# A change to a kernel

A Trainium2 kernel in raw Bass. Each change is traced through the code before it is run; then its result is given, and at the end why.

## The inputs

From the reference program:

~~~python
D_MODEL = 1024
BATCH = 1
SEQ = 512
DEPTH = 1
HEAD_DIM = 64
DIFF_HEADS = 4
DIFF_VDIM = 2 * HEAD_DIM
DIFF_WIDTH = DIFF_HEADS * DIFF_VDIM
DIL_HEADS = 4
DIL_WIDTH = DIL_HEADS * HEAD_DIM
DIL_WINDOWS = (128, 512, 2048)
DIL_DILATIONS = (1, 4, 16)
DIL_NKEYS = DIL_WINDOWS[0] // DIL_DILATIONS[0] + 1
MEM_HEADS = 4
MEM_WIDTH = MEM_HEADS * HEAD_DIM
N_MEM = 256
D_MIX = DIFF_WIDTH + DIL_WIDTH + MEM_WIDTH
C_DIFF_Q = 0
C_DIFF_K = C_DIFF_Q + DIFF_WIDTH
C_DIFF_V = C_DIFF_K + DIFF_WIDTH
C_DIL_Q = C_DIFF_V + DIFF_WIDTH
C_DIL_K = C_DIL_Q + DIL_WIDTH
C_DIL_V = C_DIL_K + DIL_WIDTH
C_MEM_Q = C_DIL_V + DIL_WIDTH
D_IN = C_MEM_Q + MEM_WIDTH
Q_BLOCK = 128
DIL_Q_BLOCK = 64
N_EXPERTS = 32
TOP_K = 4
D_FF = D_MODEL
SWIGLU_ALPHA = 1.702
SWIGLU_LIMIT = 7.0
MOE_BLOCK = 256
NORM_EPS = 1e-5
kernel_name = "hymba_diff_dilated_mem_moe_block"
_drawn_inputs = setup_inputs
def setup_inputs(seed: int = 0) -> dict:
    key = jax.random.key(seed)
    ks = jax.random.split(key, 18)
    f32 = jnp.float32
    def nrm(k, shape, scale):
        return jax.random.normal(k, shape, f32) * scale
    return {
        "x": nrm(ks[0], (BATCH, SEQ, D_MODEL), 1.0),
        "mem": nrm(ks[1], (BATCH, N_MEM, D_MODEL), 1.0),
        "attn_norm_g": 1.0 + nrm(ks[2], (DEPTH, D_MODEL), 0.02),
        "mem_norm_g": 1.0 + nrm(ks[3], (DEPTH, D_MODEL), 0.02),
        "w_in": nrm(ks[4], (DEPTH, D_MODEL, D_IN), D_MODEL ** -0.5),
        "diff_lambda_qk": nrm(ks[5], (DEPTH, 4, HEAD_DIM), 0.1),
        "diff_subln_g": 1.0 + nrm(ks[6], (DEPTH, DIFF_VDIM), 0.02),
        "w_mem_kv": nrm(ks[7], (DEPTH, D_MODEL, 2 * MEM_WIDTH), D_MODEL ** -0.5),
        "w_out": nrm(ks[8], (DEPTH, D_MIX, D_MODEL), D_MIX ** -0.5),
        "ffn_norm_g": 1.0 + nrm(ks[9], (DEPTH, D_MODEL), 0.02),
        "w_router": nrm(ks[10], (DEPTH, D_MODEL, N_EXPERTS), D_MODEL ** -0.5),
        "b_router": nrm(ks[11], (DEPTH, N_EXPERTS), 0.01),
        "w_gate_up": nrm(ks[12], (DEPTH, N_EXPERTS, D_MODEL, 2 * D_FF), D_MODEL ** -0.5),
        "b_gate_up": nrm(ks[13], (DEPTH, N_EXPERTS, 2 * D_FF), 0.01),
        "w_down": nrm(ks[14], (DEPTH, N_EXPERTS, D_FF, D_MODEL), D_FF ** -0.5),
        "b_down": nrm(ks[15], (DEPTH, N_EXPERTS, D_MODEL), 0.01),
        "final_norm_g": 1.0 + nrm(ks[16], (D_MODEL,), 0.02),
    }
def setup_inputs(seed=0):
    import zlib
    import numpy as np
    out = dict(_drawn_inputs(seed))
    spreads = {}
    factors = {'mem_norm_g': 6.366,
     'b_gate_up': 23.871,
     'b_down': 27.567,
     'final_norm_g': 8.171,
     'diff_lambda_qk': 3.029,
     'diff_subln_g': 6.07,
     'ffn_norm_g': 3.053,
     'b_router': 4.22}
    for name, (base, spread) in spreads.items():
        noise = np.random.default_rng([zlib.crc32(name.encode()), seed]).standard_normal(out[name].shape)
        drawn = base * np.exp(spread * noise) if base else spread * noise
        out[name] = __import__('jax').numpy.asarray(drawn.astype(out[name].dtype))
    for name, factor in factors.items():
        out[name] = (out[name] * factor).astype(out[name].dtype)
    return out
~~~

## The kernel

This version passes the check below. Parts that the changes do not touch are left out, as marked.

~~~python
import math
from contextlib import ExitStack
import numpy as np
import concourse.bass as bass
from concourse import mybir
F32 = mybir.dt.float32
F32R = mybir.dt.float32r
I32 = mybir.dt.int32
U32 = mybir.dt.uint32
ALU = mybir.AluOpType
ACT = mybir.ActivationFunctionType
AX_X = mybir.AxisListType.X
P = 128
D = 1024
KT = D // P
S = 512
NT = S // P
MEM = 256
DH = 64
HEADS = 4
DIL = ((128, 1), (512, 4), (2048, 16))
E = 32
# ... lines 23 to 28 left out
SCALE = DH ** -0.5
NEG = -1e30
UC = 512
HALF = KT // 2 * UC
# ... lines 33 to 35 left out
ROWS = S + P
# ... lines 37 to 41 left out
def position_tables():
    p = np.arange(P)[:, None]
    dist = p - (np.arange(S)[None, :] - (S - P))
    slopes = [2.0 ** (-8.0 * (i + 1) / 8) for i in range(8)]
    out = np.full((8, P, S), NEG, np.float32)
    for h in range(HEADS):
# ... lines 48 to 50 left out
        out[HEADS + h] = np.where(count > 0, term, NEG)
    return out.astype(np.float32)
def constants():
# ... lines 54 to 57 left out
    c[:, C_ONES:C_ONES + P] = 1.0
    c[:, C_IOTA:C_IOTA + P] = p[None, :]
    for t in range(NT):
        c[:, C_TOK + t] = t * P + p + 1
    c[:, C_IDLE] = S + p + 1
# ... lines 63 to 73 stand in the diff
                final_norm_g, const, postab, out):
    x_rows = x.rearrange("b (t p) d -> p (b t) d", p=P)
    mem_rows = mem.rearrange("b (t p) d -> p (b t) d", p=P)
    out_rows = out.rearrange("b (t p) d -> p (b t) d", p=P)
    h_dram = nc.dram_tensor("normed_rows", (S, D), F32).ap()
# ... lines 79 to 85 left out
    with ExitStack() as ctx:
        def sb(name, shape, dt):
            return ctx.enter_context(nc.sbuf_tensor(name, shape, dt))
        def sem(name):
            return ctx.enter_context(nc.semaphore(name))
        raw = sb("raw", [P, 6, HALF], F32)
        w_hi = sb("w_hi", [P, 4, HALF], F32R)
        w_lo = sb("w_lo", [P, 4, HALF], F32R)
        R = sb("turned", [P, 2 * KT * S], F32R)
        F = sb("arena", [P, 15360], F32)
# ... lines 96 to 102 stand in the diff
        tri = cst[:, C_TRI:C_TRI + P]
        ones = cst[:, C_ONES:C_ONES + P]
        iota = cst[:, C_IOTA:C_IOTA + P]
        g_attn, g_mem, g_ffn = (gains[:, i * KT:(i + 1) * KT] for i in range(3))
        g_mix = gains[:, 3 * KT:3 * KT + 1]
        act_hi = R[:, 0:KT * S].rearrange("p (k s) -> p k s", k=KT)
        act_lo = R[:, KT * S:].rearrange("p (k s) -> p k s", k=KT)
        xr = F[:, 0:4096].rearrange("p (t d) -> p t d", t=NT)
# ... lines 111 to 114 left out
        qk = F[:, 0:7168].rearrange("p (i s) -> p i s", i=14)
        dil_v = F[:, 7168:8192].rearrange("p (t n) -> p t n", t=NT)
        mem_v = F[:, 8192:8704].rearrange("p (t n) -> p t n", t=2)
        mem_k = F[:, 8704:9216].rearrange("p (t n) -> p t n", t=2)
        pos = F[:, 9216:13312].rearrange("p (h u) -> p h u", h=8)
# ... lines 120 to 126 stand in the diff
        at = [10496]
        def small(n):
            at[0] += n
            assert at[0] <= 12288
            return F[:, at[0] - n:at[0]]
# ... lines 132 to 179 left out
        hi_ready, lo_ready, half_used = sem("hi_ready"), sem("lo_ready"), sem("half_used")
        dve_seq = sem("dve_seq")
# ... lines 182 to 184 left out
        proj_in, proj_out = sem("proj_in"), sem("proj_out")
        lam_dots, lam_exp, lam_ready = sem("lam_dots"), sem("lam_exp"), sem("lam_ready")
        sc_ready, max_done, exp_done, prob_ready = (
            sem(n) for n in ("sc_ready", "max_done", "exp_done", "prob_ready"))
        pt_in, pt_out, mix_lo, pv_done, out_done = (
            sem(n) for n in ("pt_in", "pt_out", "mix_lo", "pv_done", "out_done"))
        x_again, wo_done, x1_ready = sem("x_again"), sem("wo_done"), sem("x1_ready")
# ... lines 192 to 206 left out
        gf_in, fin_in, fin_out = sem("gf_in"), [sem(f"fin_in{t}") for t in range(NT)], sem("fin_out")
        out_sent = sem("out_sent")
        tasks = attention_tasks()
        real = {t: i for i, t in enumerate(t for t in tasks if t and t[0] != "mix")}
        turned = {t: i for i, t in enumerate(t for t in tasks if t)}
        by_turn = list(turned)
        NR, NTURN = len(real), len(turned)
        LAG_T, LAG_V = 2, 3
        STEPS = len(tasks) + LAG_V
        def task(i):
            return tasks[i] if 0 <= i < len(tasks) else None
        def is_real(t):
            return t is not None and t[0] != "mix"
        def n_keys(t):
            return MEM if t[0] == "mem" else P * (t[2] + 1)
        def turned_index(r):
            return turned[list(real)[r]]
        TILES = [(0, MEM, True, 0, 0), (0, MEM, True, P, 0), (0, MEM, False, MEM, 0), (0, MEM, False, MEM, P)]
        for u in (1, 2, 3, 4):
# ... lines 226 to 235 stand in the diff
            else:
                eng.wait_ge(proj_in, sum(not t[5] for t in TILES[:n + 1]))
        def raw_slot(m, h):
            return (2 * m + h) % 6
        def raw_value(m, h):
# ... lines 241 to 243 left out
        def _(sp):
            sp.dma_start(mr, mem_rows).then_inc(mem_in, 16)
            sp.dma_start(cst[:, :], const).then_inc(const_in, 16)
            for i, g in enumerate((attn_norm_g, mem_norm_g, ffn_norm_g)):
                sp.dma_start(gain_rows[i * KT:(i + 1) * KT, :], g.rearrange("o (k p) -> (o k) p", p=P)).then_inc(gains_in, 16)
            sp.dma_start(gain_rows[3 * KT:, :], diff_subln_g).then_inc(gains_in, 16)
            def first_phase(half):
                u, k0 = half // 2, half % 2 * (KT // 2)
                sp.dma_start(raw[:, half % 4, :].rearrange("p (k n) -> p k n", k=KT // 2),
                             phase_a[u][:, k0:k0 + KT // 2, :]).then_inc(raw_in[half % 4], 16)
            first_phase(0)
            first_phase(1)
            sp.dma_start(xr, x_rows).then_inc(x_in, 16)
            for half in range(2, 2 * PHASE_A_UNITS):
                if half >= 4:
                    sp.wait_ge(lo_ready, half - 3)
# ... lines 260 to 266 stand in the diff
                    if b is not None or 2 * m + h >= 6:
                        sp.wait_ge(lo_ready, 11 + 2 * m + h if b is None else b * 12 + (11 + 2 * m + h))
                    sp.dma_start(raw[:, raw_slot(m, h), :].rearrange("p (k n) -> p k n", k=KT // 2),
                                 gu_dram[bass.ds(e, 1), :, h * (KT // 2):(h + 1) * (KT // 2), c * UC:(c + 1) * UC]
                                 .rearrange("e p k n -> p (e k) n")).then_inc(raw_in[raw_slot(m, h)], 16)
            def down(e, c, m, b=None):
                for h in range(2):
                    sp.wait_ge(lo_ready, 11 + 2 * m + h if b is None else b * 12 + (11 + 2 * m + h))
                    k0 = c * (KT // 2) + h * (KT // 4)
                    sp.dma_start(raw[:, raw_slot(m, h), :].rearrange("p (k n) -> p k n", k=KT // 4),
                                 dn_dram[bass.ds(e, 1), :, k0:k0 + KT // 4, :]
                                 .rearrange("e p k n -> p (e k) n")).then_inc(raw_in[raw_slot(m, h)], 16)
            sp.wait_ge(lo_ready, 14)
            gate_up(0, 0, 0)
            sp.wait_ge(lo_ready, 16)
            gate_up(0, 1, 1)
            sp.wait_ge(mix_lo, 2 * NT)
            sp.wait_ge(pv_done, NR)
            gate_up(0, 2, 2)
            sp.wait_ge(wo_done, 2 * NT)
            sp.dma_start(sum_dram[0:S, :].rearrange("(t p) d -> p t d", p=P), xr).then_inc(x1_sent, 16)
            for t in range(NT):
                sp.wait_ge(normed, 6 + t + 1)
                sp.dma_start(h_dram[t * P:(t + 1) * P, :], xn[:, t, :]).then_inc(rows_out, 16)
            gate_up(0, 3, 3)
            sp.wait_ge(tab_ready, 1)
            loops = sp.value_load(loops_i[0:1, :], min_val=E - 1, max_val=MAX_LOOPS)
            gate_up(sp.value_load(exp_i[0:1, 1:2], min_val=0, max_val=E - 1), 0, 4)
            down(0, 0, 5)
            with sp.Fori(1, loops) as b:
                before, e, after = (sp.value_load(exp_i[0:1, bass.ds(b + i, 1)], min_val=0, max_val=E - 1)
# ... lines 298 to 301 left out
                down(before, 1, 3, b)
                gate_up(after, 0, 4, b)
                down(e, 0, 5, b)
            before = sp.value_load(exp_i[0:1, bass.ds(loops - 1, 1)], min_val=0, max_val=E - 1)
            e = sp.value_load(exp_i[0:1, bass.ds(loops, 1)], min_val=0, max_val=E - 1)
# ... lines 307 to 312 left out
            sp.wait_ge(y_sent, loops * 16 + 32)
            for t in range(NT):
                sp.dma_start(xr[:, t, :], sum_dram[t * P:(t + 1) * P, :]).then_inc(fin_in[t], 16)
            for t in range(NT):
                sp.wait_ge(fin_out, t + 1)
                sp.dma_start(out_rows[:, t, :], xr[:, t, :]).then_inc(out_sent, 16)
            sp.wait_ge(rows_out, 16 * NT)
            sp.wait_ge(out_sent, 16 * NT)
        @block.gpsimd
        def _(pool):
            pool.dma_start(lam_in, diff_lambda_qk.to_broadcast([P, 4, DH])).then_inc(lam_in_s, 16)
            pool.wait_ge(exp_done, NR)
# ... lines 325 to 328 left out
            pool.dma_start(sum_dram[S:ROWS, :], xn[:, 0, :]).then_inc(y_sent, 16)
# ... lines 330 to 334 left out
            pool.dma_start(g_final, final_norm_g.unsqueeze(0).to_broadcast([P, D])).then_inc(gf_in, 16)
# ... lines 336 to 347 left out
            def scatter(b, n_idx):
                copied, rows, sent = pool.snap(n_idx), pool.snap(b + 2), pool.snap(b * 16 + 16)
# ... lines 350 to 352 left out
                pool.wait_ge(y_free, rows)
                pool.sem_inc(scatter_go, 1)
                pool.indirect_dma_start(sum_dram, bass.IndirectOffsetOnAxis(idx_scatter, 0),
                                        y_row, None, compute_op=ALU.add).then_inc(y_sent, 16)
# ... lines 357 to 365 left out
        def _(a):
            def hi(half, slot, raw_ap, raw_sem, value):
                a.wait_ge(raw_sem, value)
                if not isinstance(half, int) or half >= 4:
                    a.wait_ge(half_used, half - 3)
                a.activation(w_hi[:, slot, :], raw_ap, ACT.Copy).then_inc(hi_ready, 1)
            def hi_a(half):
                hi(half, half % 4, raw[:, half % 4, :], raw_in[half % 4], 16 * (half // 4 + 1))
            def hi_m(m, h, b=None):
                half = 16 + 2 * m + h
                value = raw_value(m, h)
                hi(half if b is None else b * 12 + half, half % 4, raw[:, raw_slot(m, h), :],
                   raw_in[raw_slot(m, h)], value if b is None else b * 32 + value)
            def mean_square(src, col):
                a.activation(junk, src, ACT.Square, scale=1.0 / math.sqrt(D),
                             accum_out=nrm[:, 0, col:col + 1]).then_inc(squares, 1)
# ... lines 382 to 386 left out
            hi_a(0)
            hi_a(1)
# ... lines 389 to 395 left out
            for t in range(NT):
                a.wait_ge(squares, 2 + t)
                mean_square(xr[:, t, :], t)
            a.wait_ge(lam_dots, 1)
            a.activation(lamw[:, 2:4], lamw[:, 0:2], ACT.Exp).then_inc(lam_exp, 1)
            hi_a(2)
            hi_a(3)
            def proj_evac(n, dst, width):
                wait_tile(a, n)
                a.activation(dst, psum[proj_bank(n)][:, 0:width], ACT.Copy).then_inc(proj_out, 1)
            for j in range(2):
                proj_evac(j, mem_k[:, j, :], MEM)
            for t in range(2):
                proj_evac(2 + t, mem_v[:, t, :], MEM)
            for k in range(KT):
                a.wait_ge(turn_in, KT + k + 1)
# ... lines 412 to 433 stand in the diff
                    a.wait_ge(pt_in, ti + 1)
                    if t[0] == "mix":
                        src = psum[4 + ti % 2][:, :].rearrange("p (k s) -> p k s", k=4)
                        dst = act_hi[:, 4 * t[1]:4 * t[1] + 4, t[2] * P:(t[2] + 1) * P]
                        a.activation(dst, src, ACT.Copy,
                                     scale=g_mix if t[1] == 0 else 1.0).then_inc(pt_out, 1)
                    else:
# ... lines 441 to 444 left out
                        a.activation(pt[:, r % 2, 0:n], psum[4 + ti % 2][:, 0:n], ACT.Copy).then_inc(pt_out, 1)
                t = task(i)
                if is_real(t):
                    r = real[t]
                    st = stat[:, r % 8, :]
                    n = n_keys(t)
                    a.wait_ge(max_done, r + 1)
                    if t[0] == "mem":
                        if r >= 2:
                            a.wait_ge(pt_in, turned_index(r - 2) + 1)
                        a.activation(probs[:, r % 2, 0, 0:n], psum[2 * (r % 2)][:, 0:n], ACT.Exp,
                                     bias=st[:, 2:3], scale=SCALE, accum_out=st[:, 4:5]).then_inc(exp_done, 1)
                    else:
                        branches = 2 if t[0] == "diff" else 1
                        for j in range(branches):
# ... lines 460 to 473 stand in the diff
                    a.wait_ge(ht_in, i + 1)
                    if t >= 2:
# ... lines 476 to 481 stand in the diff
                             accum_out=gate_s[:, t:t + 1]).then_inc(gates_e, 1)
            def turn_x(q, n):
                a.wait_ge(xtp_done, n)
                bank = psum[6 + q][:, :].rearrange("p (k s) -> p k s", k=4)
                for k in range(4):
# ... lines 487 to 497 left out
            def y_out(used, column, sent):
                a.wait_ge(half_used, used)
# ... lines 500 to 509 left out
            hi_m(2, 0)
            hi_m(2, 1)
            hi_m(3, 0)
            sigmoid(0, 1)
            hi_m(3, 1)
            hi_m(4, 0)
            sigmoid(1, 2)
            hi_m(4, 1)
            sigmoid(2, 3)
            a.wait_ge(half_used, 16 + 2 * 3 + 1)
            turn_x(0, 2)
            a.wait_ge(half_used, 16 + 2 * 3 + 2)
# ... lines 522 to 526 left out
            with a.Fori(1, loops) as b:
# ... lines 528 to 538 left out
                a.wait_ge(half_used, b * 12 + (16 + 2 * 2 + 1))
                turn_x(0, b + 2)
                hi_m(3, 1, b)
                a.wait_ge(half_used, b * 12 + (16 + 2 * 2 + 2))
# ... lines 543 to 577 left out
        def _(v):
# ... lines 579 to 583 left out
            def rsqrt(n):
                ms, y, t1, t2 = (nrm[:, i, 0:n] for i in range(4))
                link(v.tensor_scalar(ms, ms, EPS, None, ALU.add))
                link(v.tensor_scalar(t1.bitcast(I32), ms.bitcast(I32), 1, None, ALU.arith_shift_right))
                link(v.tensor_scalar(y.bitcast(I32), t1.bitcast(I32), -1, 0x5F3759DF, ALU.mult, ALU.add))
                for _ in range(3):
                    link(v.scalar_tensor_tensor(out=t1, in0=y, scalar=-0.5, in1=y, op0=ALU.mult, op1=ALU.mult))
                    link(v.tensor_tensor(t2, t1, ms, ALU.mult))
                    link(v.scalar_tensor_tensor(out=y, in0=t2, scalar=1.5, in1=y, op0=ALU.add, op1=ALU.mult))
            def lo(half, slot, raw_ap):
                v.wait_ge(hi_ready, half + 1)
                v.tensor_tensor(w_lo[:, slot, :], raw_ap, w_hi[:, slot, :].bitcast(F32),
                                ALU.subtract).then_inc(lo_ready, 1)
            def lo_a(half):
                lo(half, half % 4, raw[:, half % 4, :])
            def lo_m(m, h, b=None):
                half = 16 + 2 * m + h
                lo(half if b is None else b * 12 + half, half % 4, raw[:, raw_slot(m, h), :])
            v.wait_ge(gains_turned, 1)
            link(v.tensor_copy(gains[:, :], psum[0][:, 0:3 * KT + 1]))
            v.tensor_scalar(g_mix, g_mix, 1.0 - LAM_INIT, None, ALU.mult).then_inc(gains_ready, 1)
            v.wait_ge(gains_ready, 1)
            v.wait_ge(squares, 2)
            rsqrt(2)
            for t in range(2):
                v.tensor_scalar(mr[:, t, :], mr[:, t, :], nrm[:, 1, t:t + 1], None, ALU.mult).then_inc(normed, 1)
            lo_a(0)
            lo_a(1)
            for k in range(KT):
                v.wait_ge(turn_hi, k + 1)
                v.scalar_tensor_tensor(out=act_lo[:, k, 0:MEM], in0=psum[k][:, 0:MEM], scalar=g_mem[:, k:k + 1],
                                       in1=act_hi[:, k, 0:MEM].bitcast(F32), op0=ALU.mult,
                                       op1=ALU.subtract).then_inc(turn_lo, 1)
            v.wait_ge(lam_in_s, 16)
            for j in range(2):
                link(v.tensor_tensor_reduce(lam_in[:, 2 * j, :], lam_in[:, 2 * j, :], lam_in[:, 2 * j + 1, :],
                                            1.0, 0.0, ALU.mult, ALU.add, lamw[:, j:j + 1]))
            v.tensor_copy(lamw[:, 6:8], lamw[:, 0:2]).then_inc(lam_dots, 1)
            v.wait_ge(squares, 2 + NT)
            rsqrt(NT)
            for t in range(NT):
                v.tensor_scalar(xr[:, t, :], xr[:, t, :], nrm[:, 1, t:t + 1], None, ALU.mult).then_inc(normed, 1)
            lo_a(2)
            lo_a(3)
            v.wait_ge(lam_exp, 1)
            link(v.tensor_tensor(lamw[:, 4:5], lamw[:, 3:4], lamw[:, 2:3], ALU.subtract))
            link(v.tensor_scalar(lamw[:, 5:6], lamw[:, 4:5], LAM_INIT, None, ALU.subtract))
            for k in range(KT):
                v.wait_ge(turn_hi, KT + k + 1)
# ... lines 633 to 639 stand in the diff
                r = real[t]
                st = stat[:, r % 8, :]
                n = n_keys(t)
                v.wait_ge(sc_ready, r + 1)
                if t[0] == "mem":
                    link(v.tensor_reduce(st[:, 0:1], psum[2 * (r % 2)][:, 0:n], AX_X, ALU.max))
                    v.tensor_scalar(st[:, 2:3], st[:, 0:1], -SCALE, None, ALU.mult).then_inc(max_done, 1)
                    return
                if r >= 2:
                    v.wait_ge(pt_in, turned_index(r - 2) + 1)
                branches = 2 if t[0] == "diff" else 1
                table = t[1] if t[0] == "diff" else HEADS + t[1]
                for j in range(branches):
                    link(v.tensor_tensor_reduce(probs[:, r % 2, j, 0:n], psum[2 * (r % 2) + j][:, 0:n],
                                                pos[:, table, S - n:S], SCALE, NEG, ALU.add, ALU.max,
                                                st[:, j:j + 1]))
                v.tensor_scalar(st[:, 2:2 + branches], st[:, 0:branches], -1.0, None,
                                ALU.mult).then_inc(max_done, 1)
            def combine(t):
                r = real[t]
                st = stat[:, r % 8, :]
                n = n_keys(t)
                v.wait_ge(exp_done, r + 1)
                if t[0] != "diff":
# ... lines 664 to 666 left out
                link(v.tensor_scalar(st[:, 7:8], st[:, 7:8], lamw[:, 5:6], None, ALU.mult))
                p1, p2 = probs[:, r % 2, 0, 0:n], probs[:, r % 2, 1, 0:n]
                link(v.tensor_scalar(p1, p1, st[:, 6:7], None, ALU.mult))
                v.scalar_tensor_tensor(out=p1, in0=p2, scalar=st[:, 7:8], in1=p1, op0=ALU.mult,
                                       op1=ALU.add).then_inc(prob_ready, 1)
            mixes = [0]
            def finish(t):
                if t[0] == "mix":
                    ti = turned[t]
                    mixes[0] += 1
                    v.wait_ge(pt_out, ti + 1)
                    src = psum[4 + ti % 2][:, :].rearrange("p (k s) -> p k s", k=4)
                    part = (slice(None), slice(4 * t[1], 4 * t[1] + 4), slice(t[2] * P, (t[2] + 1) * P))
                    v.scalar_tensor_tensor(out=act_lo[part], in0=src, scalar=g_mix if t[1] == 0 else 1.0,
                                           in1=act_hi[part].bitcast(F32), op0=ALU.mult,
                                           op1=ALU.subtract).then_inc(mix_lo, 1)
# ... lines 683 to 739 stand in the diff
                                 top_f[:, :, 0:TOPK].unsqueeze(3).to_broadcast([P, NT, TOPK, E]), ALU.is_equal))
            link(v.tensor_tensor(chosen, picked[:, :, 0, :], picked[:, :, 1, :], ALU.add))
# ... lines 742 to 747 stand in the diff
            for j in (2, 3):
                link(v.scalar_tensor_tensor(out=n_blk, in0=count, scalar=float(P * j), in1=n_blk,
                                            op0=ALU.is_gt, op1=ALU.add))
            link(v.tensor_copy(cum[:, 0, E:2 * E], n_blk))
            cur = 0
            for shift in (1, 2, 4, 8, 16):
                link(v.tensor_tensor(cum[:, 1 - cur, E:2 * E], cum[:, cur, E:2 * E],
                                     cum[:, cur, E - shift:2 * E - shift], ALU.add))
# ... lines 756 to 758 left out
            for t in range(NT):
                link(v.scalar_tensor_tensor(out=slots[:, t, :], in0=b_start, scalar=float(P),
                                            in1=psum[0][:, t * E:(t + 1) * E], op0=ALU.mult, op1=ALU.add))
            link(v.tensor_tensor(picked_slot, picked, slots.unsqueeze(2).to_broadcast([P, NT, TOPK, E]), ALU.mult))
            link(v.tensor_reduce(slot_f, picked_slot.rearrange("p t k e -> p (t k) e"), AX_X, ALU.add))
# ... lines 764 to 770 left out
            for t in range(NT):
                link(v.tensor_scalar(gate_e[:, t, :], gate_e[:, t, :], gate_s[:, t:t + 1], None, ALU.mult))
# ... lines 773 to 775 left out
            link(v.tensor_tensor(e_cmp, blocks.unsqueeze(2).to_broadcast([P, MAX_BLOCKS, E]),
                                 b_end.unsqueeze(1).to_broadcast([P, MAX_BLOCKS, E]), ALU.is_ge))
            link(v.tensor_reduce(exp_f, e_cmp, AX_X, ALU.add))
# ... lines 779 to 783 left out
            link(v.tensor_tensor(blk_hot[:, :, 2, :], blocks.unsqueeze(1).to_broadcast([P, pairs, MAX_BLOCKS]),
                                 blk_f.unsqueeze(2).to_broadcast([P, pairs, MAX_BLOCKS]), ALU.is_equal))
            v.tensor_tensor(blk_hot[:, :, 1, :], blk_hot[:, :, 2, :],
                            gate_e.rearrange("p t k -> p (t k)").unsqueeze(2).to_broadcast([P, pairs, MAX_BLOCKS]),
# ... lines 788 to 797 left out
            v.wait_ge(half_used, 16)
# ... lines 799 to 826 left out
            def clamp(c, n):
# ... lines 828 to 833 left out
                v.scalar_tensor_tensor(out=prod_c[:, c % 2, :], in0=up_c[:, c % 2, :], scalar=1.0,
                                       in1=gate_c[:, c % 2, :], op0=ALU.add, op1=ALU.mult).then_inc(prod_ready, 1)
            def activate(c, n):
                v.wait_ge(sig_ready, n)
                v.wait_ge(prod_ready, n)
                v.tensor_tensor(act[:, c * 256:(c + 1) * 256], prod_c[:, c % 2, :], sig_c[:, c % 2, :],
                                ALU.mult).then_inc(act_ready, 1)
# ... lines 841 to 868 left out
            with v.Fori(1, loops) as b:
# ... lines 870 to 893 left out
                lo_m(5, 0, b)
                turn_act(0, b * 2 + 1)
                lo_m(5, 1, b)
                clamp(0, b * 4 + 5)
            b = loops
            lo_m(0, 0, b)
            turn_act(1, b * 2)
            lo_m(0, 1, b)
            lo_m(1, 0, b)
            activate(0, b * 4 + 1)
            lo_m(1, 1, b)
            clamp(1, b * 4 + 2)
            lo_m(2, 0, b)
            activate(1, b * 4 + 2)
            lo_m(2, 1, b)
            clamp(2, b * 4 + 3)
            lo_m(3, 0, b)
            activate(2, b * 4 + 3)
            lo_m(3, 1, b)
# ... lines 913 to 915 left out
            lo_m(4, 0, b)
            activate(3, b * 4 + 4)
            turn_act(0, b * 2 + 1)
            lo_m(4, 1, b)
            lo_m(5, 0, b)
            turn_act(1, b * 2 + 2)
            lo_m(5, 1, b)
            v.wait_ge(gf_in, 16)
            v.wait_ge(squares, 10 + NT)
            rsqrt(NT)
            for t in range(NT):
                v.scalar_tensor_tensor(out=xr[:, t, :], in0=xr[:, t, :], scalar=nrm[:, 1, t:t + 1], in1=g_final,
                                       op0=ALU.mult, op1=ALU.mult).then_inc(fin_out, 1)
        @block.tensor
        def _(pe):
            def three(bank, a, b, first=False, last=False):
                pe.matmul(bank, a[0], b[0], start=first, stop=False)
                pe.matmul(bank, a[0], b[1], start=False, stop=False)
# ... lines 934 to 943 stand in the diff
                        pe.wait_ge(lo_ready, half + 1)
                    if turned_out:
                        ins = three(bank, w_part(half % 4, at0, at0 + P),
                                    (act_hi[:, k, s0:s0 + width], act_lo[:, k, s0:s0 + width]), k == 0, k == KT - 1)
                    else:
                        ins = three(bank, (act_hi[:, k, s0:s0 + P], act_lo[:, k, s0:s0 + P]),
# ... lines 950 to 956 stand in the diff
            pe.wait_ge(gains_ready, 1)
            pe.wait_ge(normed, 2)
            for k in range(KT):
                for t in range(2):
                    ins = pe.transpose(psum[k][:, t * P:(t + 1) * P], mr[:, t, k * P:(k + 1) * P], ident)
                ins.then_inc(turn_in, 1)
            pe.wait_ge(turn_lo, KT)
            for n in range(4):
                project(n)
            pe.wait_ge(normed, 6)
            pe.wait_ge(proj_out, 4)
            for k in range(KT):
                for t in range(NT):
# ... lines 970 to 985 stand in the diff
                    q0 = qb * P
                    if kind == "diff":
                        for j in range(2):
                            rows = slice(j * DH, (j + 1) * DH)
                            ins = pe.matmul(psum[2 * (r % 2) + j][:, 0:n], qk[rows, h, q0:q0 + P],
                                            qk[rows, 4 + h, 0:n], start=True, stop=True)
                    else:
                        rows = slice(h % 2 * DH, (h % 2 + 1) * DH)
                        q_tile, keys = (8, qk[rows, 10 + h // 2, 0:n]) if kind == "dil" \
                            else (12, mem_k[rows, h // 2, :])
# ... lines 996 to 1016 stand in the diff
                        for kb in range(n_keys(t) // P):
                            ins = pe.transpose(psum[4 + ti % 2][:, kb * P:(kb + 1) * P],
                                               probs[:, r % 2, 0, kb * P:(kb + 1) * P], ident)
                    ins.then_inc(pt_in, 1)
                t = task(i - LAG_V)
                if is_real(t):
                    kind, h, qb = t
                    r = real[t]
                    pe.wait_ge(pt_out, turned[t] + 1)
                    if r >= 2:
                        pe.wait_ge(out_done, r - 1)
                    nb = n_keys(t) // P
                    for kb in range(nb):
# ... lines 1030 to 1044 stand in the diff
                pe.wait_ge(normed, 6 + t + 1)
                for q in range(2):
                    i = 2 * t + q
                    if i >= 4:
                        pe.wait_ge(ht_out, i - 3)
                    for k in range(4):
                        ins = pe.transpose(psum[i % 4][:, k * P:(k + 1) * P],
                                           xn[:, t, (4 * q + k) * P:(4 * q + k + 1) * P], ident)
# ... lines 1053 to 1058 left out
            for t in range(NT):
                bank = psum[0][:, t * E:(t + 1) * E]
                for before in range(t):
                    pe.matmul(bank, ones, chosen[:, before, :], start=before == 0, stop=False)
# ... lines 1063 to 1073 left out
            def half_in(m, h, b):
                half = 16 + 2 * m + h
                pe.wait_ge(lo_ready, half + 1 if b is None else b * 12 + (half + 1))
                return half % 4
            def gate_up(m, c, b, n_free, rows=None, n_pick=None, turns=None):
                pe.wait_ge(gu_free, n_free)
                for h in range(2):
                    slot = half_in(m, h, b)
                    if rows is not None:
                        pe.wait_ge(xlo_ready, rows[h])
                    for kk in range(4):
                        k = 4 * h + kk
                        ins = three(psum[c][:, :], (hx[:, k, :], lx[:, k, :]), w_part(slot, kk * UC, (kk + 1) * UC),
                                    first=k == 0)
                    ins.then_inc(half_used, 1)
# ... lines 1089 to 1100 left out
            def turn_acts(q, n):
                pe.wait_ge(act_ready, n)
                for k in range(4):
                    c0 = (4 * q + k) * P
# ... lines 1105 to 1113 left out
            def down(m, u, b, n_act, turn=None):
                pe.wait_ge(alo_ready, n_act)
                for h in range(2):
                    slot = half_in(m, h, b)
                    for kk in range(2):
                        k = 4 * u + 2 * h + kk
                        for c in range(2):
                            at0 = kk * D + c * 512
                            ins = three(psum[4 + c][:, :], (ha[:, k, :], la[:, k, :]),
                                        w_part(slot, at0, at0 + 512), last=k == KT - 1)
                    ins.then_inc(half_used, 1)
# ... lines 1125 to 1174 left out
~~~

## The check

Each version is built for the chip and then run in the instruction-level simulator with its race detector on. The run must end, and the outputs must be finite and agree with the reference within bounds. A version can fail by a data race, a semaphore race, a deadlock, NaN or inf, wrong values, a read of memory that it has not written, or a refusal by the build. The simulator fills memory that was never written with NaN and refuses most reads of bytes that still belong to an earlier tile.

## Change 1, to the kernel above

~~~diff
--- before.py
+++ after.py
@@ -63,11 +63,15 @@
     c[:, C_ROWMOD] = np.where(p < 2 * E, p % E, -1)
     return c
 def attention_tasks():
-    tasks, late = [], []
+    tasks = [("diff", h, qb) for qb in range(NT) for h in range(HEADS)]
+    late = []
     for qb in range(NT):
-        heads = [(kind, h, qb) for kind in ("diff", "dil", "mem") for h in range(HEADS)]
-        tasks += heads[:1] + late + heads[1:]
-        late = [("mix", 0, qb), ("mix", 1, qb)]
+        heads = [(kind, h, qb) for kind in ("dil", "mem") for h in range(HEADS)]
+        if qb == 0:
+            tasks += heads[:2] + [("mix", 0, t) for t in range(NT)] + heads[2:]
+        else:
+            tasks += heads[:1] + late + heads[1:]
+        late = [("mix", 1, qb)]
     return tasks + [None] + late
 def hymba_layer(nc, x, mem, attn_norm_g, mem_norm_g, w_in, diff_lambda_qk, diff_subln_g, w_mem_kv,
                 w_out, ffn_norm_g, w_router, b_router, w_gate_up, b_gate_up, w_down, b_down,
@@ -96,7 +100,7 @@
         cst = sb("cst", [P, N_CONST], F32)
         gains = sb("gains", [P, 3 * KT + 1], F32)
         stat = sb("stat", [P, 8, 8], F32)
-        nrm = sb("nrm", [P, 4, 4], F32)
+        nrm = sb("nrm", [P, 4, 16], F32)
         lamw = sb("lamw", [P, 8], F32)
         psum = [ctx.enter_context(nc.psum_tensor(f"bank{i}", [P, 512], F32)) for i in range(8)]
         ident = cst[:, C_IDENT:C_IDENT + P]
@@ -120,7 +124,7 @@
         probs = F[:, 13312:15360].rearrange("p (i j s) -> p i j s", i=2, j=2)
         diff_v = raw[:, 4, :].rearrange("p (t n) -> p t n", t=NT)
         pt = raw[:, 5, 0:1024].rearrange("p (i s) -> p i s", i=2)
-        mix = raw[:, 5, 1024:2048]
+        mix = raw[:, 5, 1024:2048].rearrange("p (i n) -> p i n", i=2)
         xn = F[:, 4096:8192].rearrange("p (t d) -> p t d", t=NT)
         hT = F[:, 8192:10240].rearrange("p (i k s) -> p i k s", i=2, k=KT)
         w_rt = F[:, 10240:10496].rearrange("p (k e) -> p k e", k=KT)
@@ -226,10 +230,21 @@
             TILES += [(u, 512, False, 0, t * P) if u == 3 else (u, S, True, t * P, 0) for t in range(NT)]
         TILES += [(5, 256, False, 0, t * P) for t in range(NT)] + [(5, S, True, 256 + j * P, 0) for j in range(2)]
         N_IN = len(TILES)
-        TILES += [(u, 512, False, 0, t * P) for u in (6, 7) for t in range(NT)]
-        TILES = [t + (n + 1 == len(TILES) or TILES[n + 1][0] != t[0],) for n, t in enumerate(TILES)]
+        N_DENSE = 16
+        TILES += [(u, 512, False, 0, t * P) for t in range(NT) for u in (6, 7)]
+        TILES = [t + (all(other[0] != t[0] for other in TILES[n + 1:]),) for n, t in enumerate(TILES)]
         def proj_bank(n):
-            return n % 4 if n < N_IN else n - N_IN
+            return n % 4 if n < N_DENSE else 0 if n == len(TILES) - 1 else 7
+        FILL, at_step = {}, 0
+        for n in range(N_DENSE, len(TILES)):
+            if n >= N_IN:
+                at_step = max(at_step, tasks.index(("mix", 1, (n - N_IN) // 2)) + LAG_V + 1)
+            for part in ((None,) if TILES[n][1] == 256 else (0, 1)):
+                FILL[at_step] = (n, part)
+                at_step += 1
+        DONE = {i + 1: n for i, (n, part) in FILL.items() if part != 0}
+        SPLIT = {1: 10, 3: 11, 9: 12, 11: 13, 17: 14, 19: 15}
+        ALL_STEPS = max(STEPS, max(DONE) + 1)
         def wait_tile(eng, n):
             if TILES[n][5]:
                 eng.wait_ge(half_used, 2 * TILES[n][0] + 2)
@@ -260,7 +275,7 @@
                 first_phase(half)
                 if half == 3:
                     sp.dma_start(pos, postab.rearrange("h p u -> p h u")).then_inc(pos_in, 16)
-            sp.wait_ge(sc_ready, NR)
+            sp.wait_ge(pt_in, turned[("mix", 0, NT - 1)] + 1)
             sp.dma_start(xr, x_rows).then_inc(x_again, 16)
             def gate_up(e, c, m, b=None):
                 for h in range(2):
@@ -412,22 +427,19 @@
                 a.activation(act_hi[:, k, :], psum[k][:, :], ACT.Copy,
                              scale=g_attn[:, k:k + 1]).then_inc(turn_hi, 1)
             n = 4
-            for u in range(1, 6):
-                hi_a(2 * u + 2)
-                hi_a(2 * u + 3)
-                if u in (1, 2, 4):
-                    first = {1: 0, 2: 4, 4: 8}[u]
-                    dsts = [(qk[:, first + i, :], S) for i in range(4)]
-                elif u == 3:
-                    dsts = [(diff_v[:, t, :], 512) for t in range(NT)]
-                else:
-                    dsts = [(dil_v[:, t, :], 256) for t in range(NT)] + [(qk[:, 12 + i, :], S) for i in range(2)]
-                for dst, width in dsts:
-                    proj_evac(n, dst, width)
-                    n += 1
-            hi_a(14)
-            hi_a(15)
+            dsts = [(qk[:, i, :], S) for i in range(8)] + [(diff_v[:, t, :], 512) for t in range(NT)]
+            dsts += [(qk[:, 8 + i, :], S) for i in range(4)]
+            dsts += [(dil_v[:, t, :], 256) for t in range(NT)] + [(qk[:, 12 + i, :], S) for i in range(2)]
+            for n in range(4, N_DENSE):
+                if n % 4 == 0:
+                    hi_a(n // 2 + 2)
+                    hi_a(n // 2 + 3)
+                proj_evac(n, *dsts[n - 4])
             for i in range(STEPS):
+                if DONE.get(i, N_IN) < N_IN:
+                    proj_evac(DONE[i], *dsts[DONE[i] - 4])
+                if i in SPLIT:
+                    hi_a(SPLIT[i])
                 t = task(i - LAG_T)
                 if t is not None:
                     ti = turned[t]
@@ -460,14 +472,10 @@
                             ins = a.activation(probs[:, r % 2, j, 0:n], probs[:, r % 2, j, 0:n], ACT.Exp,
                                                bias=st[:, 2 + j:3 + j], accum_out=st[:, 4 + j:5 + j])
                         ins.then_inc(exp_done, 1)
-            hi_m(0, 0)
-            hi_m(0, 1)
-            for t in range(NT):
-                a.wait_ge(wo_done, NT + t + 1)
+            for t in range(NT):
+                a.wait_ge(wo_done, 2 * t + 2)
                 a.wait_ge(squares, 6 + t)
                 mean_square(xr[:, t, :], t)
-            hi_m(1, 0)
-            hi_m(1, 1)
             for t in range(NT):
                 for q in range(2):
                     i = 2 * t + q
@@ -476,6 +484,7 @@
                         a.wait_ge(lg_in, t - 1)
                     a.activation(hT[:, t % 2, 4 * q:4 * q + 4, :],
                                  psum[i % 4][:, :].rearrange("p (k s) -> p k s", k=4), ACT.Copy).then_inc(ht_out, 1)
+                hi_m(t // 2, t % 2)
             a.wait_ge(top_ready, 1)
             for t in range(NT):
                 a.activation(gate_e[:, t, :], top[:, t, 0:TOPK], ACT.Exp, bias=ntop[:, t:t + 1],
@@ -633,7 +642,7 @@
                 v.scalar_tensor_tensor(out=act_lo[:, k, :], in0=psum[k][:, :], scalar=g_attn[:, k:k + 1],
                                        in1=act_hi[:, k, :].bitcast(F32), op0=ALU.mult,
                                        op1=ALU.subtract).then_inc(turn_lo, 1)
-            for half in range(4, 16):
+            for half in range(4, 10):
                 lo_a(half)
             v.wait_ge(pos_in, 16)
             def soft(t):
@@ -683,57 +692,58 @@
                     return
                 kind, h, qb = t
                 r = real[t]
-                o = psum[6 + r % 2]
+                o = psum[6][:, r % 2 * 256:(r % 2 + 1) * 256]
                 v.wait_ge(pv_done, r + 1)
                 if kind != "diff":
-                    at0 = 512 + 256 * (kind == "mem") + h * DH
-                    v.tensor_scalar(mix[:, at0:at0 + DH], o[:, 0:DH], stat[:, r % 8, 6:7], None,
+                    if qb >= 2 and (kind, h) == ("dil", 0):
+                        v.wait_ge(pt_in, turned[("mix", 1, qb - 2)] + 1)
+                    at0 = 256 * (kind == "mem") + h * DH
+                    v.tensor_scalar(mix[:, qb % 2, at0:at0 + DH], o[:, 0:DH], stat[:, r % 8, 6:7], None,
                                     ALU.mult).then_inc(out_done, 1)
                     return
-                if h == 0 and qb:
-                    v.wait_ge(pt_in, turned[("mix", 1, qb - 1)] + 1)
-                mine = mix[:, h * P:(h + 1) * P]
+                mine = qk[:, h, qb * P:(qb + 1) * P]
                 link(v.tensor_copy(mine, o[:, 0:P]))
-                ins = v.tensor_tensor_reduce(o[:, 256:256 + P], mine, mine, 1.0 / P, 0.0, ALU.mult, ALU.add,
-                                             nrm[:, 0, h:h + 1])
-                if h < HEADS - 1:
+                ins = v.tensor_tensor_reduce(o[:, P:2 * P], mine, mine, 1.0 / P, 0.0, ALU.mult, ALU.add,
+                                             nrm[:, 0, h * NT + qb:h * NT + qb + 1])
+                if (h, qb) != (HEADS - 1, NT - 1):
                     ins.then_inc(out_done, 1)
                     return
                 link(ins)
-                rsqrt(HEADS)
-                for g in range(HEADS):
-                    ins = v.tensor_scalar(mix[:, g * P:(g + 1) * P], mix[:, g * P:(g + 1) * P],
-                                          nrm[:, 1, g:g + 1], None, ALU.mult)
-                ins.then_inc(out_done, 1)
-            for i in range(STEPS):
+                rsqrt(HEADS * NT)
+                rows = qk[:, 0:HEADS, :].rearrange("p h (q d) -> p (h q) d", q=NT)
+                v.tensor_tensor(rows, rows, nrm[:, 1, :].unsqueeze(2).to_broadcast([P, HEADS * NT, P]),
+                                ALU.mult).then_inc(out_done, 1)
+            def add_residual(n):
+                if n == N_IN:
+                    v.wait_ge(x_again, 16)
+                wait_tile(v, n)
+                c, t = (n - N_IN) % 2, (n - N_IN) // 2
+                half_row = xr[:, t, c * 512:(c + 1) * 512]
+                v.tensor_tensor(half_row, psum[proj_bank(n)][:, :], half_row, ALU.add).then_inc(wo_done, 1)
+            for i in range(ALL_STEPS):
+                if DONE.get(i, 0) >= N_IN:
+                    add_residual(DONE[i])
                 if is_real(task(i)):
                     soft(task(i))
                 if is_real(task(i - 1)):
                     combine(task(i - 1))
                 if task(i - LAG_V) is not None:
                     finish(task(i - LAG_V))
-            v.wait_ge(x_again, 16)
-            for n in range(2 * NT):
-                c, t = n // NT, n % NT
-                wait_tile(v, N_IN + n)
-                half_row = xr[:, t, c * 512:(c + 1) * 512]
-                v.tensor_tensor(half_row, psum[n][:, :], half_row, ALU.add).then_inc(wo_done, 1)
-                if n == 5:
-                    lo_m(0, 0)
-                    lo_m(0, 1)
+                if i in SPLIT:
+                    lo_a(SPLIT[i])
             v.wait_ge(router_in, 32)
             v.tensor_tensor(w_rt, w_rt, g_ffn.unsqueeze(2).to_broadcast([P, KT, E]), ALU.mult).then_inc(router_g, 1)
             v.wait_ge(squares, 6 + NT)
             rsqrt(NT)
             for t in range(NT):
                 v.tensor_scalar(xn[:, t, :], xr[:, t, :], nrm[:, 1, t:t + 1], None, ALU.mult).then_inc(normed, 1)
-            lo_m(1, 0)
-            lo_m(1, 1)
             for t in range(NT):
                 v.wait_ge(lg_in, t + 1)
                 link(v.tensor_copy(lg[:, t, :], psum[4 + t][:, 0:E]))
                 link(v.max(top[:, t, :], lg[:, t, :]))
                 link(v.max_index(top_i[:, t, :], top[:, t, :], lg[:, t, :]))
+                if t < NT - 1:
+                    lo_m(t // 2, t % 2)
             v.tensor_scalar(ntop, top[:, :, 0], -1.0, None, ALU.mult).then_inc(top_ready, 1)
             link(v.tensor_copy(top_f, top_i))
             link(v.tensor_tensor(picked, iota[:, 0:E].unsqueeze(1).unsqueeze(1).to_broadcast([P, NT, TOPK, E]),
@@ -742,6 +752,7 @@
             link(v.tensor_tensor(chosen, chosen, picked[:, :, 2, :], ALU.add))
             v.tensor_tensor(chosen, chosen, picked[:, :, 3, :], ALU.add).then_inc(chosen_ready, 1)
             link(v.memset(cum, 0.0))
+            lo_m(1, 1)
             v.wait_ge(rank_in, 1)
             count = psum[0][:, NT * E:(NT + 1) * E]
             link(v.tensor_scalar(n_blk, count, float(P), 1.0, ALU.is_gt, ALU.add))
@@ -934,10 +945,10 @@
                 return pe.matmul(bank, a[1], b[0], start=False, stop=last)
             def w_part(slot, c0, c1):
                 return w_hi[:, slot, c0:c1], w_lo[:, slot, c0:c1]
-            def project(n):
+            def project(n, part=None):
                 u, width, turned_out, c0, s0, is_last = TILES[n]
                 bank = psum[proj_bank(n)][:, 0:width]
-                for k in range(KT):
+                for k in range(KT) if part is None else range(part * (KT // 2), (part + 1) * (KT // 2)):
                     half = 2 * u + k // 4
                     at0 = k % 4 * UC + c0
                     if k % 4 == 0:
@@ -950,7 +961,21 @@
                                     w_part(half % 4, at0, at0 + width), k == 0, k == KT - 1)
                     if is_last and k == 3:
                         ins.then_inc(half_used, 1)
-                ins.then_inc(half_used if is_last else proj_in, 1)
+                if part != 0:
+                    ins.then_inc(half_used if is_last else proj_in, 1)
+            def fill(n, part):
+                if part != 1:
+                    if n < N_IN:
+                        pe.wait_ge(proj_out, n)
+                    else:
+                        pe.wait_ge(mix_lo, NT + (n - N_IN) // 2 + 1)
+                        if proj_bank(n) == 0:
+                            pe.wait_ge(exp_done, NR)
+                        elif n == N_IN:
+                            pe.wait_ge(proj_out, n)
+                        else:
+                            pe.wait_ge(wo_done, n - N_IN)
+                project(n, part)
             pe.wait_ge(const_in, 16)
             pe.wait_ge(gains_in, 64)
             pe.transpose(psum[0][:, 0:3 * KT + 1], gain_rows, ident[0:3 * KT + 1, 0:3 * KT + 1]).then_inc(gains_turned, 1)
@@ -970,16 +995,18 @@
                     ins = pe.transpose(psum[k][:, t * P:(t + 1) * P], xr[:, t, k * P:(k + 1) * P], ident)
                 ins.then_inc(turn_in, 1)
             pe.wait_ge(turn_lo, 2 * KT)
-            for n in range(4, N_IN):
+            for n in range(4, N_DENSE):
                 if n >= 8:
                     pe.wait_ge(proj_out, n - 3)
                 project(n)
-            pe.wait_ge(proj_out, N_IN)
-            for i in range(STEPS):
+            pe.wait_ge(proj_out, N_DENSE)
+            for i in range(ALL_STEPS):
                 t = task(i)
                 if is_real(t):
                     kind, h, qb = t
                     r = real[t]
+                    if r == HEADS * NT:
+                        pe.wait_ge(proj_out, N_IN)
                     n = n_keys(t)
                     if r >= 2:
                         pe.wait_ge(exp_done, r - 1)
@@ -996,21 +1023,23 @@
                         ins = pe.matmul(psum[2 * (r % 2)][:, 0:n], qk[rows, q_tile + h // 2, q0:q0 + P], keys,
                                         start=True, stop=True)
                     ins.then_inc(sc_ready, 1)
+                if i in FILL:
+                    fill(*FILL[i])
                 t = task(i - LAG_T)
                 if t is not None:
                     ti = turned[t]
                     if ti >= 2:
                         before = by_turn[ti - 2]
                         if before[0] == "mix":
-                            pe.wait_ge(mix_lo, 2 * before[2] + before[1] + 1)
+                            pe.wait_ge(mix_lo, NT * before[1] + before[2] + 1)
                         else:
                             pe.wait_ge(pt_out, ti - 1)
                     if t[0] == "mix":
-                        last_head = ("diff", HEADS - 1, t[2]) if t[1] == 0 else ("mem", HEADS - 1, t[2])
+                        last_head = ("diff", HEADS - 1, NT - 1) if t[1] == 0 else ("mem", HEADS - 1, t[2])
                         pe.wait_ge(out_done, real[last_head] + 1)
                         for k in range(4):
-                            c0 = (4 * t[1] + k) * P
-                            ins = pe.transpose(psum[4 + ti % 2][:, k * P:(k + 1) * P], mix[:, c0:c0 + P], ident)
+                            rows = mix[:, t[2] % 2, k * P:(k + 1) * P] if t[1] else qk[:, k, t[2] * P:(t[2] + 1) * P]
+                            ins = pe.transpose(psum[4 + ti % 2][:, k * P:(k + 1) * P], rows, ident)
                     else:
                         r = real[t]
                         pe.wait_ge(prob_ready, r + 1)
@@ -1030,15 +1059,12 @@
                         values = {"diff": diff_v[:, kb, h * P:(h + 1) * P],
                                   "dil": dil_v[:, kb, h * DH:(h + 1) * DH],
                                   "mem": mem_v[:, kb % 2, h * DH:(h + 1) * DH]}[kind]
-                        ins = pe.matmul(psum[6 + r % 2][:, 0:P if kind == "diff" else DH],
+                        ins = pe.matmul(psum[6][:, r % 2 * 256:r % 2 * 256 + (P if kind == "diff" else DH)],
                                         pt[:, r % 2, kb * P:(kb + 1) * P], values,
                                         start=kb == 0, stop=kb == nb - 1)
                     ins.then_inc(pv_done, 1)
-            pe.wait_ge(mix_lo, 2 * NT)
             pe.wait_ge(exp_done, NR)
             pe.wait_ge(out_done, NR)
-            for n in range(N_IN, len(TILES)):
-                project(n)
             pe.wait_ge(router_in, 32)
             pe.wait_ge(router_g, 1)
             for t in range(NT):
~~~

### Trace

1. The hunks in order.
 - `attention_tasks`: all 16 diff tasks come first, and the mix-0 tasks sit together.
 - `nrm` becomes [P,4,16]; `mix` becomes two slots of 512.
 - `TILES`, `proj_bank`, `FILL`, `DONE`, `SPLIT`: projections 16 to 33 interleave with attention, in bank 7 (the last in bank 0).
 - SP: the reload of `xr` waits `pt_in`.
 - ACT: dense evacuations stop at n=15; `hi_a(10..15)` go into the steps; `hi_m` moves into the hT loop.
 - DVE: `lo_a` is split; `finish` uses halves of bank 6; diff rows go into `qk`; residual adds go into the steps; `lo_m` moves.
 - PE: `project` by parts, `fill`, new `mix_lo` counts, PV into halves of `psum[6]`.

2. Task indices by hand: diff 0–15, dil 16–17, mix0 18–21, dil 22–23, mem 24–27, then 28, mix(1,0) at 29, mix(1,1) at 38, mix(1,2) at 47, None at 55, mix(1,3) at 56. So len is 57, STEPS 60, NR 48. Tiles: 4 for u=0, 16 for u=1..4, 6 for u=5, so N_IN=26 and 34 in all. FILL: n16–19 at steps 0–7, n20–23 at 8–11, n24 at 12–13, n25 at 14–15, n26 at 33–34, n27 at 35–36, n28 at 42–43, n32 at 60–61, n33 at 62–63. ALL_STEPS is 65.

3. Can the fills deadlock? At step 2 `fill(17,0)` waits `proj_out` 17; ACT evacuates n16 at the start of its step 2, needing only PE step 1. At step 33 n26 waits `mix_lo` 5; DVE finishes task 29 at its step 32. At step 60 n32 waits `mix_lo` 8, and task 56 finishes at DVE step 59. The score for r=16 waits `proj_out` 26; n25 ends at PE step 15 and ACT evacuates it at step 16. No cycle appears.

4. Weight slots: do late halves overwrite live ones? `hi_a(12)` waits `half_used` 9, which n19's part 0 gives at step 6; `hi_a(14)` waits 11, from n25 part 0 at step 14. With interleaved output tiles, the new `all(...)` test marks 32 as last for u=6 and 33 for u=7, so `half_used` reaches 14 and then 16 in that order. `hi_m(0,0)` waits 13, from n32 part 0. SP loads `raw` slots 0 and 1 again after `lo_ready` 14, and slots 2 and 3 after 16. Counts agree.

5. The moved `lo_m`: does DVE's `lo_m(1,1)` wait on something behind it? It waits `hi_ready` 20. ACT issues `hi_m(1,1)` before `a.wait_ge(top_ready, 1)`, and its own `lg_in` waits come from PE alone. The first three pairs follow t in step on both engines.

6. Diff outputs in `qk`: `mine = qk[:, h, qb * P:(qb + 1) * P]` replaces the query block of the same task. Only that task's score reads the block, and `pv_done` r+1 lies behind its score in PE order. The scaling is over [P,16,128]; column `h * NT + qb` matches `(h q)`, and `nrm[:, 1, :]` has exactly 16 columns. It is linked after the last reduce. ACT's later `mean_square` writes `nrm` only after `wo_done` 2, far past it. The location of `junk` is in left-out lines.

7. Reload of `xr` (F 0:4096, that is `qk` 0–7): `pt_in` 22 covers the transposes of mix0 for t=3, the last reader, and every diff score before it. The first residual waits `x_again`. For `mix`, two slots: `pt_in` of mix(1,qb-2) is awaited at dil 0 of qb 2 and 3, before the slot is rewritten.

8. `act_hi` and `act_lo` overwritten by mix0: PE's transposes are at step 20, after the u=5 fills at 15 on the in-order TensorE, so the `pt_in` that ACT awaits postdates those reads. Output tile t waits `NT + t + 1` of `mix_lo`, matching the new mix order. The wait `NT * before[1] + before[2] + 1` fits it too.

9. Bank 7: n16 waits `proj_out` 16, n17 waits 17, n26 waits 26, n27 waits `wo_done` 1. Each wait stands before part 0 of the next tile. n33 goes to bank 0 behind `exp_done` NR, after every score reader. All guarded.

10. Bank 6: does anything keep PE out while DVE reads the other half? Before, `psum[6 + r % 2]` gave each parity its own bank. Now `o = psum[6][:, r % 2 * 256:...]`, and PE writes the same bank. The old guard, `if r >= 2: pe.wait_ge(out_done, r - 1)`, stays; it only proves tasks 0..r-2 finished. Take r=5. PE step 8 needs for score 8 `exp_done` 7; for transpose 6, `prob_ready` 7; for PV 5, `pt_out` 6 and `out_done` 4. DVE step 7 runs `soft(7)`, `combine(6)` (giving `prob_ready` 7), then `finish(4)`. So PE's last news from DVE precedes `finish(4)`, which itself awaits only `pv_done` 5.

11. Could another wait close it? The fill waits of step 8 are `proj_out` and `lo_ready` 11, the latter from DVE step 1. `pt_out` 6 is ACT's copy of task 5, earlier. Nothing makes PV 5 follow `finish(4)`. Thus TensorE may write columns 256–383 of bank 6 while DVE reads 0–127 in `tensor_copy` and writes 128–255 through the reduce's output. All 128 partitions are shared. The Trainium skill's PSUM page says that two engines in one bank and quadrant at once collide even on disjoint columns, that hardware does not arbitrate, and that guarding must go by bank.

12. Do the halves also upset accumulation? `start=True` of PV r clears bits over the whole bank, but PV r-1 is already complete in PE order, and clearing leaves data alone. Values would stand, were there no collision. Elsewhere in the printed lines each bank passes from engine to engine under a wait: `turn_hi` before the DVE read, `pt_out` before the mix read.

13. Forecast: one fault, met from the first diff tasks, r=1 against `finish(0)`. PE PV and DVE `finish` share bank 6 without order. The bytes are disjoint, so a detector that goes by byte alone would let it by; that is the chief doubt. Everything else traced closes, so a data race in the form of a PSUM bank conflict is expected.

Verdict before the run: it fails with a data race (chance of passing: 42 in 100).

### Result

The version failed with a data race.

~~~text
PsumBankConflict: PSUM bank conflict (core 0): PE WRITE(bank6) and the earlier DVE WRITE(bank6) both use PSUM bank 6, partitions 0-31, and nothing orders them: the earlier instruction is DVE instruction #100 and engine PE is only synchronized with DVE instructions through #98.
Prior Instruction I-1603 : DVE TENSOR_TENSOR_REDUCE wait:S[dve_seq]>=47 out=[dt.float32@bank6_set+128:[[512, 128], [1, 128]], dt.float32@nrm_set:[[64, 128], [1, 1]]] in=[dt.float32@arena_set:[[15360, 128], [1, 128]], dt.float32@arena_set:[[15360, 128], [1, 128]], 0, 0.0078125] isa_opcode=174 verify=True op_name=TENSOR_TENSOR_REDUCE rd1_en=True subdim=0 shape=CustomDveShape.TTSS imm2=0.0 row=1 perf_max=0 stateful=False 
Current Instruction I-3325 :  PE Matmult wait:S[pt_out]>=2 out=[dt.float32@bank6_set+256:[[512, 128], [1, 128]]] in=[dt.float32@raw_set+8320:[[12288, 128], [1, 128]], dt.float32@raw_set+10752:[[12288, 128], [1, 128]]] start_tensor_calc=True stop_tensor_calc=True tile_size=(128, 128) tile_position=(0, 0)  update:S[pv_done]++1
~~~

## Trying a fix

Steps 10, 11 and 13 found this. PE I-3325, writing bank6 from column 256, is PV 1; DVE I-1603 is the reduce of `finish(0)`. `if r >= 2` gives PV 1 no `out_done` wait. Every PV r needs `out_done` r; bank 7 is taken by the fills.

~~~diff
--- before.py
+++ after.py
@@ -1053,6 +1053,6 @@
                     r = real[t]
                     pe.wait_ge(pt_out, turned[t] + 1)
-                    if r >= 2:
-                        pe.wait_ge(out_done, r - 1)
+                    if r >= 1:
+                        pe.wait_ge(out_done, r)
                     nb = n_keys(t) // P
                     for kb in range(nb):
~~~

`out_done` r comes after the last bank 6 access of task r-1, and `pv_done` already guards the other direction. PE step s now needs at most DVE step s-1, whose `finish` needs an earlier PV, so no cycle closes; the row scaling at r=15 likewise needs only PV 15. The counts stay as they were. The remaining risk is a fault hidden behind this one, such as where `junk` lies in left-out lines. Chance of passing: 83 in 100.

The patched version passed the check.

The run confirms that the wait on `out_done` r clears the conflict and that nothing fails behind it; the patched version was not run on a chip. It cures the fault, giving up the overlap of PV r with `finish` of r-1. "PE step s now needs at most DVE step s-1" is false: at step 35 n27 waits `wo_done` 1, from the start of DVE step 35. That add needs n26, which PE ends at step 34, and `x_again`, whose reload waits `pt_in` 22 from an earlier PE step, so no cycle closes.

## Why change 1 failed

The deciding rule, stated by the message and by the Trainium skill's PSUM page, is that two engines need order per bank and quadrant, even at disjoint columns. Before the change `psum[6 + r % 2]` gave each parity its own bank, so a wait two tasks back was enough. By that page a chip raises an error and can corrupt or drop data, so a chip is exposed too (not run).

The trace in hindsight. The forecast was right. Step 10 decided it, by showing that `prob_ready` precedes the `finish` whose bank PE then writes; step 13 named r=1 against `finish(0)`, the reported pair.

Step 11 is false in "The fill waits of step 8 are `proj_out` and `lo_ready` 11, the latter from DVE step 1": n20 runs whole, so it also waits `lo_ready` 12, from `lo_a(11)` at DVE step 3. That still precedes `finish(4)` at step 7, so the conclusion stands.

The result settles step 13's doubt whether the detector goes by bytes: it goes by bank. Step 6 left `junk` open on left-out lines, and step 5's source of `lg_in` also rests on left-out lines; the patched version passed, so neither hid a fault that the check finds.

To carry over. When two PSUM outputs that alternated between banks are packed into column halves of one bank on the same partitions, check that the writing engine waits for the other engine's last access, read or write, for the immediately preceding task, since a wait two tasks back protects only separate banks.
